# A change to a kernel

A Trainium2 kernel in raw Bass for eight cores. Each change is traced through the code before it is run; then its result is given, and at the end why.

## The inputs

From the reference program:

~~~python
D_MODEL = 2048
BATCH = 8
SEQ = 2048
DEPTH = 1
DEC_BATCH = 16
DEC_SEQ = 2048
PAST_LEN = 128
D_MIX = 2048
ATTN_HEADS = 8
ATTN_KV_HEADS = 2
ATTN_HEAD_DIM = 128
ATTN_WIDTH = ATTN_HEADS * ATTN_HEAD_DIM
KV_WIDTH = ATTN_KV_HEADS * ATTN_HEAD_DIM
MLSTM_HEADS = 4
MLSTM_QK_DIM = 128
MLSTM_V_DIM = 256
MLSTM_QK_WIDTH = MLSTM_HEADS * MLSTM_QK_DIM
MLSTM_WIDTH = MLSTM_HEADS * MLSTM_V_DIM
N_GATE_COLS = 4 * MLSTM_HEADS
GRID_W = 64
ROPE_THETA = 10000.0
Q_BLOCK = 128
CHUNK = 128
EPS = 1e-6
IN_SPLITS = (ATTN_WIDTH, KV_WIDTH, KV_WIDTH, ATTN_WIDTH,
             MLSTM_QK_WIDTH, MLSTM_QK_WIDTH, MLSTM_WIDTH, MLSTM_WIDTH, MLSTM_WIDTH,
             N_GATE_COLS)
D_IN_PROJ = ATTN_WIDTH + 2 * KV_WIDTH + ATTN_WIDTH + 2 * MLSTM_QK_WIDTH + 3 * MLSTM_WIDTH + N_GATE_COLS
kernel_name = "hymba_attn_mlstm_bidir_encoder"
def setup_inputs(seed: int = 0) -> dict:
    key = jax.random.key(seed)
    ks = jax.random.split(key, 9)
    x_prompt = jax.random.normal(ks[0], (BATCH, SEQ, D_MODEL), jnp.float32)
    x_sample = jax.random.normal(ks[1], (DEC_BATCH, DEC_SEQ, D_MODEL), jnp.float32)
    norm_g = 1.0 + 0.02 * jax.random.normal(ks[2], (DEPTH, D_MODEL), jnp.float32)
    w_in = jax.random.normal(ks[3], (DEPTH, D_MODEL, D_IN_PROJ), jnp.float32) * (D_MODEL ** -0.5)
    fb = jnp.linspace(3.0, 6.0, MLSTM_HEADS, dtype=jnp.float32)
    zb = jnp.zeros((MLSTM_HEADS,), jnp.float32)
    gate_base = jnp.concatenate([zb, fb, zb, fb])
    b_gates = gate_base[None, :] + 0.1 * jax.random.normal(ks[4], (DEPTH, N_GATE_COLS), jnp.float32)
    q_norm_g = 1.0 + 0.02 * jax.random.normal(ks[5], (DEPTH, ATTN_HEAD_DIM), jnp.float32)
    k_norm_g = 1.0 + 0.02 * jax.random.normal(ks[6], (DEPTH, ATTN_HEAD_DIM), jnp.float32)
    mlstm_norm_g = 1.0 + 0.02 * jax.random.normal(ks[7], (DEPTH, MLSTM_WIDTH), jnp.float32)
    w_out = jax.random.normal(ks[8], (DEPTH, D_MIX, D_MODEL), jnp.float32) * (D_MIX ** -0.5)
    return {"x_prompt": x_prompt, "x_sample": x_sample, "norm_g": norm_g, "w_in": w_in,
            "b_gates": b_gates, "q_norm_g": q_norm_g, "k_norm_g": k_norm_g,
            "mlstm_norm_g": mlstm_norm_g, "w_out": w_out}
~~~

## The kernel

This version passes the check below. Parts that the changes do not touch are left out, as marked.

~~~python
import numpy as np
from contextlib import ExitStack
import ml_dtypes
import concourse.bass as bass
import concourse.mybir as mybir
from concourse.bass_utils import run_bass_kernel_spmd
F32 = mybir.dt.float32
BF16 = mybir.dt.bfloat16
ALU = mybir.AluOpType
AF = mybir.ActivationFunctionType
AX = mybir.AxisListType
D = 2048
SEQ = 2048
NT = SEQ // 128
KC = D // 128
# ... lines 16 to 33 left out
    for nm, (src, cols) in W_TILES.items():
# ... lines 35 to 68 left out
def build_program(nseq=SEQ_PER_CORE):
    nc = bass.Bass("TRN2", target_bir_lowering=False)
    def din(name, shape, dt=F32):
        return nc.dram_tensor(name, shape, dt, kind="ExternalInput").ap()
# ... lines 73 to 84 left out
    y = nc.dram_tensor("y", [nseq, SEQ, D], F32, kind="ExternalOutput").ap()
    wd = {nm: nc.dram_tensor("wd_" + nm, [128, KC, n], BF16, kind="Internal").ap() for nm, n in wcols.items() if nm != 'G'}
    xnd = nc.dram_tensor("xnd", [SEQ, D], BF16, kind="Internal").ap()
    with ExitStack() as es:
        pe, act, dve, pool, sp = nc.tensor, nc.scalar, nc.vector, nc.gpsimd, nc.sync
        def sb(name, shape, dt):
# ... lines 91 to 97 stand in the diff
        cb = sb("cb", [128, 384], BF16)
        ccol = sb("ccol", [128, 1], F32)
        gcol = sb("gcol", [128, KC], F32)
        gqk = sb("gqk", [128, 3, 128], F32)
        biasb = sb("biasb", [128, 16], F32)
        Wg = sb("Wg", [128, KC, 32], BF16)
# ... lines 104 to 113 left out
        def bank(i):
            return PP[i // 2][:, 512 * (i % 2):512 * (i % 2) + 512]
        def bankb(i):
            return PP[i // 2].bitcast(BF16)[:, 1024 * (i % 2):1024 * (i % 2) + 1024]
        def csl(c):
            return slice(c * 128, (c + 1) * 128)
        mixflat = mixT[:, :, :].rearrange("p k t -> p (k t)")
        arflat = arena[:, :]
        def carve(region, off, shape, dt):
            n = int(np.prod(shape[1:]))
            nb = n * (4 if dt == F32 else 2)
            base, size = (arflat, ARENA) if region == 'ar' else (mixflat, 65536)
            assert off % 4 == 0 and off + nb <= size, (region, off, nb)
            v = base[:, off // 2:(off + nb) // 2]
            if dt == F32:
                v = v.bitcast(F32)
            if len(shape) == 3:
                v = v.rearrange("p (a b) -> p a b", a=shape[1])
            return v
        xin = [carve('ar', 8192 * i, [128, D], F32) for i in range(3)] + [carve('mx', 8192 * i, [128, D], F32) for i in range(2)]
# ... lines 134 to 140 stand in the diff
        NPT = 6
        PT = [carve('ar', o, [128, 1024], BF16) for o in (0, 2048, 4096, 6144, 24576, 26624)]
        zb = [carve('ar', 12352 + 1024 * i, [128, 256], F32) for i in range(8)]
        zp = [carve('mx', o + 1024 * i, [128, 256], F32) for o in (20480, 53248) for i in range(4)]
        zpair = [carve('mx', o, [128, 512], F32) for o in (20480, 22528, 53248, 55296)]
        obf = [carve('ar', o, [128, 4, 128], BF16) for o in (28672, 29696, 22528, 23552)]
# ... lines 147 to 163 left out
        Csb = carve('ar', 8224, [128, NT - 1, 257], BF16)
        kxf = carve('ar', 16128, [128, NT - 1, 128], BF16)
        kxb = [carve('ar', 19968 + 256 * i, [128, 128], BF16) for i in range(4)]
        Pm = [[carve('ar', 20992 + 512 * i + 256 * d, [128, 128], BF16) for d in range(2)] for i in range(2)]
        Csf = [carve('ar', 22016 + 768 * i, [128, 257], BF16) for i in range(2)]
        ob = [carve('ar', 23552 + 512 * i, [128, 256], BF16) for i in range(2)]
# ... lines 170 to 176 stand in the diff
        w_ = {nm: sem("w_" + nm) for nm in wcols if nm != 'G'}
# ... lines 178 to 184 stand in the diff
        ld_res = [sem("ld_res%d" % i) for i in range(4)]
        st_y = [sem("st_y%d" % i) for i in range(4)]
        p_xt, p_q, p_qx, p_z, p_sc, p_pv, p_pa, p_g = (sem("p_" + n) for n in ("xt", "q", "qx", "z", "sc", "pv", "pa", "g"))
        p_qk, p_c0, p_v, p_kx, p_st, p_fr, p_nu, p_oz, p_ot, p_o = (sem("p_" + n) for n in ("qk", "c0", "v", "kx", "st", "fr", "nu", "oz", "ot", "o"))
        a_ss, a_xs, a_qs, a_th, a_ex, a_g, a_mq, a_v, a_h, a_oz, a_os, a_mx = (
            sem("a_" + n) for n in ("ss", "xs", "qs", "th", "ex", "g", "mq", "v", "h", "oz", "os", "mx"))
        d_rl, d_xs, d_hT, d_xg, d_t1, d_rq, d_ta, d_qx, d_z, d_r4, d_n4, d_r5, d_n5 = (
            sem("d_" + n) for n in ("rl", "xs", "hT", "xg", "t1", "rq", "ta", "qx", "z", "r4", "n4", "r5", "n5"))
        d_g, d_mk, d_kx, d_ub, d_pm, d_uf, d_mx, d_dn, d_hr, d_h, d_so, d_sz, d_rm, d_ob, d_y, d_hX, d_w = (
            sem("d_" + n) for n in ("g", "mk", "kx", "ub", "pm", "uf", "mx", "dn", "hr", "h", "so", "sz", "rm", "ob", "y", "hX", "w"))
        g_rs, g_t2, g_rq, g_qr, g_two, g_one, g_csb, g_csf, g_rm, g_w = (
            sem("g_" + n) for n in ("rs", "t2", "rq", "qr", "two", "one", "csb", "csf", "rm", "w"))
        def vq(s, p, T):
            return 64 * s + 16 * p + T + 1
        def vz(s, p, T):
            return 64 * s + 16 * p + T + 1
        def vt(s, t):
            return 256 * s + t + 1
# ... lines 203 to 210 left out
        def vh(s, h, c):
            return 64 * s + 16 * h + c + 1
# ... lines 213 to 216 left out
        def vst(s, h, c):
            return 60 * s + 15 * h + 16 - c
# ... lines 219 to 238 left out
        def wslot(nm, s):
            i, c0, c1 = slot(nm, s)
            return WR[i][:, :, c0:c1]
# ... lines 242 to 293 left out
        def at(s, t, kind):
            return [(p, T, b) for k, p, T, b in ready.get((s, t), []) if k == kind]
# ... lines 296 to 301 left out
        def block_of(t):
            return t // 8 - 1 if t % 8 == 0 and t >= 8 else None
        G1, G2, G3, GT = 205, 209, 213, 192
# ... lines 305 to 314 stand in the diff
            ring = {6: None, 7: None}
            def x_transpose(T):
                for half in range(2):
                    if half == 0:
                        pe.wait_ge(a_xs, vp(0, T))
                    else:
                        pe.wait_ge(d_xs, vp(0, T))
                    if T > 0:
                        pe.wait_ge(d_hT, 2 * T - 1 + half)
# ... lines 324 to 326 left out
            def q_unit(s, p, T, b):
                nh = nheads(p)
                ncol = 512 if nh == 3 else 256
                W = wslot(qname(p), s)
                if T == 0:
                    pe.wait_ge(weights_in(qname(p), s), vw(qname(p), s))
                if p == 0:
                    if s == 0:
                        pe.wait_ge(d_hT, 2 * T + 2)
                    elif T == 0:
                        pe.wait_ge(d_hX, 16 * s)
                        pe.wait_ge(d_y, 64 * s)
# ... lines 339 to 345 stand in the diff
            def z_unit(s, p, T, b, half=0):
                W = wslot('Z%d' % p, s)
# ... lines 348 to 354 stand in the diff
                    yield
            def q_transpose(s, T):
                tp = bankb(2)[:, 0:384].rearrange("p (h e) -> p h e", h=3)
                pe.wait_ge(g_qr, vq(s, 0, T))
# ... lines 359 to 411 left out
            def values(s, t):
# ... lines 413 to 429 left out
                m.then_inc(p_pv, 1)
            def gate_products(s, t):
                pg = bank(7)
                if 2 <= t - GT < 10:
                    i = t - GT - 2
                    if i == 0:
                        pe.wait_ge(g_w, 1)
                        pe.wait_ge(wp_['G'], 16)
                        was, pw, iw = ring[7]
                        if was == 'A':
                            pe.wait_ge(a_qs, vq(s, pw, iw))
                        else:
# ... lines 442 to 448 stand in the diff
                elif t == G1:
                    pe.wait_ge(d_g, vg(s, 1))
                    pe.wait_ge(c_f, 16 * s + 16)
                    for c in range(4):
                        m = pe.matmul(pg[:, csl(c)], Gsb[:, csl(c)], cfT[:, 0, :], start=True, stop=True)
                    m.then_inc(p_g, 1)
                elif t == G2:
# ... lines 456 to 460 left out
                    pe.matmul(pg[:, csl(3)], gt["gi"].rearrange("p t c -> p (t c)"), cfT[:, 0, :], start=True, stop=True).then_inc(p_g, 1)
                elif t == G3:
                    pe.wait_ge(d_g, vg(s, 13))
                    pe.matmul(pg[:, csl(0)], cfT[:, 1, :], diag, start=True, stop=True).then_inc(p_g, 1)
# ... lines 465 to 501 left out
            def out_transpose(s, h, c):
# ... lines 503 to 506 left out
                else:
                    pe.wait_ge(d_ub, vst(s, h, 1))
# ... lines 509 to 511 left out
            def states(s, h):
                W = wslot('QKV%d' % h, s)
                pe.wait_ge(weights_in('QKV%d' % h, s), vw('QKV%d' % h, s))
                for tb in (3, 2, 1, 0):
                    for which in range(2):
                        b = 1 - which
                        if tb < 3:
                            if which == 0:
# ... lines 520 to 522 left out
                        elif h == 0:
                            pe.wait_ge(a_ex, vt(s, 255))
# ... lines 525 to 531 stand in the diff
                    for c in range(4 * tb + 3, 4 * tb - 1, -1):
                        i = 15 - c
                        if c == 0:
                            pe.wait_ge(a_v, vh(s, h, 13))
                            pe.wait_ge(a_mq, 16 * s + 4 * h + 4)
                            pe.matmul(bank(7)[:, 0:128], kTm[:, csl(0)], qTm[:, csl(0)], start=True, stop=True).then_inc(p_c0, 1)
                        b = (6, 7, 2, 3)[i % 4]
                        if i >= 4:
                            pe.wait_ge(a_v, vh(s, h, i - 4))
                        elif h == 0:
                            pe.wait_ge(d_z, vz(s, 3, 15))
                            pe.wait_ge(d_g, vg(s, 14))
                        else:
# ... lines 545 to 551 stand in the diff
                        elif h > 0:
                            pe.wait_ge(d_uf, vu(s, h - 1, 14))
# ... lines 554 to 556 left out
                        pe.transpose(bankb(4)[:, 0:128], kTm[:, csl(c)], identb).then_inc(p_kx, 1)
                        if c + 2 < NT:
                            state_b(s, h, c + 2)
            def front(s, h, c):
                if c == 1:
                    pe.wait_ge(d_kx, vh(s, h, 15))
                else:
                    pe.wait_ge(d_uf, vu(s, h, c - 2))
                pe.matmul(bank(4)[:, 0:128], kTm[:, csl(c)], qTm[:, csl(c)], start=True, stop=True)
                pe.matmul(bank(4)[:, 128:385], kxf[:, c - 1, :], vext[:, c - 1, :], start=True, stop=True).then_inc(p_fr, 1)
            def numer(s, h, c):
                i = c % 2
                pe.wait_ge(d_pm, vh(s, h, c))
                if c >= 2:
                    pe.wait_ge(d_h, vh(s, h, c - 2))
                else:
                    pe.wait_ge(a_v, vh(s, h, 15))
                if c > 0:
                    pe.wait_ge(g_csf, vu(s, h, c - 1))
                else:
                    pe.wait_ge(g_csb, vst(s, h, 1))
# ... lines 578 to 584 left out
            def outputs(s, h):
                W = wslot('OZ%d' % h, s)
                pe.wait_ge(weights_in('OZ%d' % h, s), vw('OZ%d' % h, s))
                for c in range(NT):
                    b = 6 + c % 2
                    if 0 < c < NT - 1:
                        front(s, h, c + 1)
                    if c > 0:
# ... lines 593 to 608 stand in the diff
                        numer(s, h, 0)
            def project(s):
                for k in range(64):
                    nb, T = divmod(k, NT)
                    W = wslot('OUT%d' % nb, s)
                    if T == 0:
                        pe.wait_ge(weights_in('OUT%d' % nb, s), vw('OUT%d' % nb, s))
                    if k == 0:
                        for i in range(4):
                            pe.wait_ge(ld_mx[i], 128 * (s + 1))
# ... lines 619 to 637 left out
        def scalar_program():
            def x_square(s, T, src, junk):
                b = T % 2
                if s == 0:
                    act.wait_ge(ld_x[T % 5], 16 * (T // 5 + 1))
# ... lines 643 to 655 stand in the diff
            def x_scale(s, T, src, dst):
                b = T % 2
                act.wait_ge(g_rs, vp(s, T))
                act.wait_ge(a_ss, vp(s, T))
                act.activation(dst[:, 0:1024], src[:, 0:1024], AF.Copy, scale=st[:, 4 + b:5 + b]).then_inc(a_xs, 1)
            def q_square(s, p, T, b):
# ... lines 662 to 664 left out
                act.wait_ge(d_xg, vq(s, p, T))
                if vq(s, p, T) > 2:
                    act.wait_ge(d_rq, vq(s, p, T) - 2)
# ... lines 668 to 680 left out
            def z_tanh(s, p, T, b):
                act.wait_ge(p_z, vz(s, p, T))
                if T >= 8 and not early(s, p, T - 8):
                    act.wait_ge(d_n5, vb(s, 8 * p + 2 * (T // 4) - 3))
                elif T < 8 and p > 0:
                    act.wait_ge(d_n5, vb(s, 8 * p + 2 * (T // 4) - 3))
                act.activation(zt(s, p, T), bank(b)[:, 0:256], AF.Tanh, scale=0.5).then_inc(a_th, 1)
            def early_tanh(T):
                act.wait_ge(p_z, vz(0, 0, T + 1))
                act.activation(zpair[T // 2], bank(6 + T // 2 % 2), AF.Tanh, scale=0.5).then_inc(a_th, 2)
            def first_pass(s):
# ... lines 692 to 697 left out
                for T in range(NT):
                    if s == 0 and T + 2 < NT:
                        x_scale(0, T + 2, xin[(T + 2) % 5], xn0[(T + 2) % 3])
                    if s == 0 and T + 3 < NT:
                        x_square(0, T + 3, xin[(T + 3) % 5], xn0[T % 3])
                    if s == 0 and T in (8, 12):
# ... lines 704 to 709 stand in the diff
                    if 0 <= t < 256:
                        act.wait_ge(p_sc, vt(s, t))
# ... lines 712 to 722 stand in the diff
                        act.wait_ge(a_g, 5 * s + 1)
                        act.activation(lf, lf, AF.Ln, bias=1.0).then_inc(a_g, 1)
# ... lines 725 to 731 left out
                        act.wait_ge(d_g, vg(s, 32))
                        act.activation(thr[:, :, :].rearrange("p t c -> p (t c)"), tA, AF.Exp, scale=-1.0).then_inc(a_g, 1)
# ... lines 734 to 762 stand in the diff
                        i = (c - 1) % 2
                        act.wait_ge(d_so, vh(s, h, c - 1))
# ... lines 765 to 779 left out
                    if c < NT:
                        i = c % 2
                        act.wait_ge(p_oz, vh(s, h, c))
# ... lines 783 to 793 left out
        def vector_program():
            def x_var(s, T):
                b = T % 2
                dve.wait_ge(a_ss, vp(s, T))
                if vp(s, T) > 2:
                    dve.wait_ge(g_rs, vp(s, T) - 2)
                dve.tensor_scalar(st[:, 2 + b:3 + b], st[:, b:b + 1], 1.0 / D, EPS, ALU.mult, ALU.add).then_inc(d_rl, 1)
            def x_scale(s, T, src, dst):
                b = T % 2
                dve.wait_ge(g_rs, vp(s, T))
                dve.wait_ge(a_ss, vp(s, T))
                dve.tensor_scalar(dst[:, 1024:2048], src[:, 1024:2048], st[:, 4 + b:5 + b], None, ALU.mult).then_inc(d_xs, 1)
            def x_evict(T):
# ... lines 807 to 813 stand in the diff
                dve.wait_ge(p_q, vq(s, p, T))
                if vq(s, p, T) > 2:
                    dve.wait_ge(g_t2, vq(s, p, T) - 2)
                    dve.wait_ge(d_t1, vq(s, p, T) - 2)
                dve.tensor_tensor(xg[r][:, 0:nh, :], bank(b)[:, 0:nh * 128].rearrange("p (h e) -> p h e", h=nh), gqk[:, 0:nh, :],
                                  ALU.mult).then_inc(d_xg, 1)
            def q_cos(s, p, T):
                nh, r = nheads(p), T % 2
                dve.wait_ge(d_xg, vq(s, p, T))
                dve.wait_ge(ld_rope[r], vrope(s, p, T))
                if vq(s, p, T) > 2:
                    dve.wait_ge(g_qr, vq(s, p, T) - 2)
                dve.tensor_tensor(t1[r][:, 0:nh, :], xg[r][:, 0:nh, :], tab[r][:, 0:1, :].to_broadcast([128, nh, 128]),
                                  ALU.mult).then_inc(d_t1, 1)
            def q_sum(s, p, T):
                nh, r = nheads(p), T % 2
                dve.wait_ge(a_qs, vq(s, p, T))
                if vq(s, p, T) > 2:
                    dve.wait_ge(g_rq, vq(s, p, T) - 2)
                dve.tensor_scalar(st[:, 24 + 4 * r:24 + 4 * r + nh], st[:, 8 + 4 * r:8 + 4 * r + nh], 1.0 / 128, EPS,
                                  ALU.mult, ALU.add).then_inc(d_rq, 1)
# ... lines 835 to 895 left out
            def gate_steps(s, t):
                gi, lf, bb, gbc, imx, Mx, tA = (gt[n] for n in gnames)
                pg = bank(7)
# ... lines 899 to 959 left out
            def attention(s):
                for t in range(-1, 258):
# ... lines 962 to 982 left out
                    for p, T, b in at(s, t, 'Z'):
# ... lines 984 to 986 left out
                        block_end(s, block_of(t - 1))
            def state_b(s, h, c):
# ... lines 989 to 994 stand in the diff
                else:
                    dve.wait_ge(g_csb, vst(s, h, c + 1))
                    dve.wait_ge(d_ub, vst(s, h, c + 1))
                    dve.scalar_tensor_tensor(Ub, Ub, lam[:, c, 4 + h:5 + h], pd, ALU.mult, ALU.add).then_inc(d_ub, 1)
            def masks(s, h, c, src):
                for d in range(2):
                    v = dve.scalar_tensor_tensor(Pm[c % 2][d], src, eX[:, c, 4 * d + h:4 * d + h + 1], maskb[d], ALU.mult, ALU.mult)
                v.then_inc(d_pm, 1)
            def pre_var(s, h, tb, place):
                T = pre(s, h, tb, place)
                if T is not None:
                    x_var(s + 1, T)
# ... lines 1007 to 1017 stand in the diff
                        i = 15 - c
                        if c == 0:
                            dve.wait_ge(p_c0, 4 * s + h + 1)
                            masks(s, h, 0, bank(7)[:, 0:128])
                        tp = bankb(4)[:, 0:128]
                        dve.wait_ge(p_kx, vh(s, h, i))
                        if c < NT - 4:
                            dve.wait_ge(p_st, vst(s, h, c + 4))
                        if c > 0:
                            v = dve.tensor_scalar(kxb[c % 4], tp, eXl[:, c, 4 + h:5 + h], None, ALU.mult)
                        if c < NT - 1:
                            v = dve.tensor_scalar(kxf[:, c, :], tp, eXl[:, c, h:h + 1], None, ALU.mult)
# ... lines 1030 to 1035 stand in the diff
                            pre_scale(s, h, tb, 1)
                state_b(s, h, 1)
            def state_f(s, h, c):
                pd = bank(4)[:, 128:385]
# ... lines 1040 to 1043 left out
                else:
                    dve.wait_ge(d_uf, vu(s, h, c - 1))
                    dve.scalar_tensor_tensor(Uf, Uf, lam[:, c, h:h + 1], pd, ALU.mult, ALU.add).then_inc(d_uf, 1)
            def outputs(s, h):
                for c in range(NT + 1):
# ... lines 1049 to 1075 left out
                    if c > 0:
                        i = (c - 1) % 2
                        dve.wait_ge(a_os, vh(s, h, c - 1))
                        dve.tensor_scalar(st[:, 66 + i:67 + i], st[:, 64 + i:65 + i], 1.0 / 64, 16.0 * EPS, ALU.mult, ALU.add).then_inc(d_rm, 1)
                    if c < NT:
# ... lines 1081 to 1083 left out
                        dve.scalar_tensor_tensor(hA[i], PP[i][:, 512:768], st[:, 61 + 12 * i:62 + 12 * i], hA[i], ALU.mult, ALU.add).then_inc(d_h, 1)
                    if c > 0:
# ... lines 1086 to 1088 left out
                        dve.scalar_tensor_tensor(ob[i], soz[i][:, 0:256], st[:, 68 + i:69 + i], soz[i][:, 256:512],
                                                 ALU.mult, ALU.mult).then_inc(d_ob, 1)
            def project(s):
                for k in range(64):
                    b = k % 4
                    dve.wait_ge(p_o, 64 * s + k + 1)
                    dve.wait_ge(ld_res[b], 16 * (16 * s + k // 4 + 1))
                    if 16 * s + k // 4 > 0:
                        dve.wait_ge(st_y[b], 16 * (16 * s + k // 4))
# ... lines 1098 to 1105 stand in the diff
                attention(s)
                for h in range(4):
                    states(s, h)
                    outputs(s, h)
                project(s)
        def gpsimd_program():
            def x_root(s, T):
                b = T % 2
                pool.wait_ge(d_rl, vp(s, T))
                if vp(s, T) > 2:
                    pool.wait_ge(a_xs, vp(s, T) - 2)
                    pool.wait_ge(d_xs, vp(s, T) - 2)
                pool.tensor_tensor(st[:, 4 + b:5 + b], st[:, 2 + b:3 + b], nhalf, ALU.pow).then_inc(g_rs, 1)
            def q_sin(s, p, T):
                nh, r = nheads(p), T % 2
                xrot = xg[r][:, 0:nh, :].rearrange("p h (r f e) -> p (h r) f e", r=2, f=2)[:, :, ::-1, :]
                pool.wait_ge(d_xg, vq(s, p, T))
                pool.wait_ge(ld_rope[r], vrope(s, p, T))
                if vq(s, p, T) > 2:
                    pool.wait_ge(d_ta, vq(s, p, T) - 2)
# ... lines 1126 to 1138 left out
            def load(nm):
                pool.dma_start(out=wslot(nm, 0), in_=wsrc[nm]).then_inc(wp_[nm], 16)
# ... lines 1141 to 1143 left out
            def first_pass(s):
# ... lines 1145 to 1150 left out
                for T in range(NT):
                    if s == 0 and T + 3 < NT:
                        x_root(0, T + 3)
                    if s == 0 and T == 3:
                        pool.wait_ge(g_w, 1)
                        pool.dma_start(out=Wg[:, :, 0:16], in_=wsrc['G']).then_inc(wp_['G'], 16)
                    q_sin(s, 0, T)
                    q_root(s, 0, T)
            def loads(t):
                if t == 12:
                    pool.wait_ge(p_q, vq(0, 0, 15))
                    saved('AB0')
                    load('AB2')
# ... lines 1164 to 1174 stand in the diff
                if t == 64 + 53:
                    pool.wait_ge(p_q, vq(0, 2, 15))
# ... lines 1177 to 1183 stand in the diff
                    load('QKV0')
            def attention(s):
                for t in range(-1, 260):
# ... lines 1187 to 1192 left out
                    if t == 2:
                        pool.wait_ge(p_sc, vt(s, 0))
# ... lines 1195 to 1203 left out
            def keep_state_b(s, h, c):
                pool.wait_ge(d_ub, vst(s, h, c))
                pool.tensor_copy(Csb[:, c - 1, :], Ub).then_inc(g_csb, 1)
            def states(s, h):
                if h == 0:
                    pool.wait_ge(p_pv, vt(s, 255))
                    pool.memset(vext[:, :, 256:257], 1.0).then_inc(g_one, 1)
                if s == 0:
                    if h == 0:
                        pool.wait_ge(p_z, vz(0, 3, 15))
                        saved('A3')
                        saved('Z3')
                    else:
                        pool.wait_ge(p_oz, vh(0, h - 1, 15))
                        saved('OZ%d' % (h - 1))
# ... lines 1219 to 1228 stand in the diff
            def outputs(s, h):
                pool.wait_ge(ld_mx[2], 128 * (s + 1))
                if s == 0 and h < 3:
                    pool.wait_ge(p_v, vh(0, h, 15))
                    saved('QKV%d' % h)
                    load('QKV%d' % (h + 1))
                for c in range(NT + 1):
                    if c + 1 < NT:
# ... lines 1237 to 1245 left out
            pool.memset(Wg[:, :, :], 0.0).then_inc(g_w, 1)
# ... lines 1247 to 1257 left out
        def sync_program():
# ... lines 1259 to 1280 left out
            def load(nm, s):
                sp.dma_start(out=wslot(nm, s), in_=wd[nm]).then_inc(w_[nm], 16)
            def save(nm):
                if nseq > 1:
                    sp.wait_ge(wp_[nm], 16)
                    sp.dma_start(out=wd[nm], in_=wslot(nm, 0)).then_inc(w_[nm], 16)
            def first_pass(s):
                if s == 0:
                    sp.dma_start(out=ccol[:], in_=c_col[:]).then_inc(c_a, 16)
                    sp.dma_start(out=cb[:], in_=c_bf[:]).then_inc(c_a, 16)
                    sp.dma_start(out=gcol[:], in_=norm_g[:]).then_inc(c_a, 16)
# ... lines 1292 to 1300 left out
                    sp.wait_ge(wp_['AB0'], 16)
                    for T in range(3, 7):
                        x_load(T)
                else:
                    sp.wait_ge(p_o, 64 * s)
                    load('Z0', s)
                    load('A1', s)
                for T in range(NT):
# ... lines 1309 to 1335 stand in the diff
                sp.dma_start(out=mixT[:, 2 * p + hh, 512 * qb:512 * qb + 512].rearrange("p (q e) -> p q e", q=4),
                             in_=obf[b % 4].rearrange("p q e -> p (q e)"), transpose=True).then_inc(ld_mx[b % 4], 16)
            def attention(s):
                for t in range(-1, 260):
# ... lines 1340 to 1345 left out
                    for p, T, b in at(s, t - 2, 'A'):
                        if t - 2 >= 0:
                            rope_after(s, p, T)
                    for p, T, b in at(s, t - 3, 'A'):
                        if t - 3 >= 0:
# ... lines 1351 to 1378 stand in the diff
                        sp.wait_ge(p_z, vz(s, 3, 15))
                    else:
                        sp.wait_ge(p_oz, vh(s, h - 1, 15))
                    load('OZ%d' % h, s)
                elif h > 0:
# ... lines 1384 to 1389 left out
            def outputs(s, h):
                if h == 3:
                    sp.wait_ge(p_v, vh(s, 3, 15))
                    sp.wait_ge(wp_['OUT0'], 16)
                    if s == 0 and nseq > 1:
                        sp.wait_ge(w_['QKV3'], 16)
                    load('OUT0', s)
                elif s > 0:
                    sp.wait_ge(p_v, vh(s, h, 15))
# ... lines 1399 to 1404 stand in the diff
            def project(s):
                sp.wait_ge(p_oz, vh(s, 3, 15))
                sp.wait_ge(wp_['OUT1'], 16)
                if s == 0 and nseq > 1:
                    sp.wait_ge(w_['OZ3'], 16)
# ... lines 1410 to 1415 left out
                for k in range(64):
                    nb, T = divmod(k, NT)
                    if T == 0 and nb in (1, 2):
                        sp.wait_ge(p_o, 64 * s + k)
                        sp.wait_ge(wp_['OUT%d' % (nb + 1)], 16)
                        load('OUT%d' % (nb + 1), s)
# ... lines 1422 to 1432 stand in the diff
                        sp.dma_start(out=tab[1], in_=c_rope[1]).then_inc(ld_rope[1], 16)
                    sp.wait_ge(d_y, 64 * s + k + 1)
                    sp.dma_start(out=y[s, csl(T), 512 * nb:512 * nb + 512], in_=ysb[k % 4]).then_inc(st_y[k % 4], 16)
# ... lines 1436 to 1444 left out
            for b in range(4):
                sp.wait_ge(st_y[b], 256 * nseq)
# ... lines 1447 to 1482 left out
~~~

## The check

Each version is built for the chip and then run in the instruction-level simulator with its race detector on. The run must end, and the outputs must be finite and agree with the reference within bounds. A version can fail by a data race, a semaphore race, a deadlock, NaN or inf, wrong values, a read of memory that it has not written, or a refusal by the build. The simulator fills memory that was never written with NaN and refuses most reads of bytes that still belong to an earlier tile.

## Change 1, to the kernel above

~~~diff
--- before.py
+++ after.py
@@ -91,7 +91,7 @@
             return es.enter_context(nc.sbuf_tensor(name, shape, dt))
         def sem(name):
             return es.enter_context(nc.semaphore(name))
-        hT = sb("hT", [128, KC, SEQ], BF16)
+        hT = sb("hT", [128, NT, KC, 128], BF16)
         mixT = sb("mixT", [128, KC, SEQ], BF16)
         WR = [sb("WR%d" % i, [128, KC, 512], BF16) for i in range(2)]
         arena = sb("arena", [128, ARENA // 2], BF16)
@@ -134,7 +134,7 @@
         xn0 = [carve('ar', 24576 + 4096 * i, [128, D], BF16) for i in range(2)] + [carve('mx', 16384, [128, D], BF16)]
         PA = PP[2].bitcast(BF16).rearrange("p (k e) -> p k e", k=KC)
         xf = [carve('mx', 49152 + 8192 * i, [128, D], F32) for i in range(2)]
-        xnm = carve('ar', 26624, [128, D], BF16)
+        xnm = [carve('ar', 23552 + 4096 * i, [128, D], BF16) for i in range(2)]
         qT = [carve('mx', 32768 + 8192 * i, [128, 2, SEQ], BF16) for i in range(2)]
         kT = [carve('mx', 49152 + 4096 * i, [128, SEQ], BF16) for i in range(2)]
         vx = [carve(*o, [128, NT, 129], BF16) for o in (('mx', 57344), ('ar', 8192))]
@@ -170,7 +170,7 @@
         soz = [carve('ar', 24576 + 2048 * i, [128, 512], F32) for i in range(2)]
         hA = [carve('ar', 28672 + 1024 * i, [128, 256], F32) for i in range(2)]
         Uf = carve('ar', 39936, [128, 257], F32)
-        Ub = carve('ar', 24576, [128, 257], F32)
+        Ub = carve('ar', 22016, [128, 257], F32)
         xres = [carve('ar', 30720 + 2048 * i, [128, 512], F32) for i in range(4)]
         ysb = [carve('ar', 2048 * i, [128, 512], F32) for i in range(4)]
         wp_ = {nm: sem("wp_" + nm) for nm in wcols}
@@ -178,7 +178,7 @@
         c_a, c_b, c_f = sem("c_a"), sem("c_b"), sem("c_f")
         ld_x = [sem("ld_x%d" % i) for i in range(5)]
         ld_xf = [sem("ld_xf%d" % i) for i in range(2)]
-        st_xn, ld_hT = sem("st_xn"), [sem("ld_hT%d" % i) for i in range(4)]
+        st_xn, ld_hT = [sem("st_xn%d" % i) for i in range(2)], [sem("ld_hT%d" % i) for i in range(4)]
         ld_rope = [sem("ld_rope%d" % i) for i in range(2)]
         ld_qx = [sem("ld_qx%d" % i) for i in range(4)]
         ld_mx = [sem("ld_mx%d" % i) for i in range(4)]
@@ -305,10 +305,9 @@
         def pre(s, h, tb, place):
             if s + 1 >= nseq or h == 3:
                 return None
-            order = [(3, 1)] if h == 0 else []
-            for k in (2, 1, 0) if h == 0 else (3, 2, 1, 0):
-                order += [(k, 0), (k, 1)] if k == 2 or (h == 0 and k == 1) else [(k, 0)]
-            return (0, 6, 11)[h] + order.index((tb, place)) if (tb, place) in order else None
+            order = ([(3, 0), (2, 0), (2, 1), (1, 0), (0, 0)], [(3, 0), (2, 0), (2, 1), (1, 0), (1, 1), (0, 0)],
+                     [(3, 0), (3, 1), (2, 0), (1, 0), (0, 0)])[h]
+            return (0, 5, 11)[h] + order.index((tb, place)) if (tb, place) in order else None
         def vp(s, T):
             return 16 * s + T + 1
         def tensor_program():
@@ -339,7 +338,7 @@
                     if T >= 3:
                         pe.wait_ge(a_qs, vq(s, 0, T - 3))
                 for kc in range(KC):
-                    m = pe.matmul(bank(b)[:, 0:ncol], hT[:, kc, csl(T)], W[:, kc, 0:ncol], start=(kc == 0), stop=(kc == KC - 1))
+                    m = pe.matmul(bank(b)[:, 0:ncol], hT[:, T, kc, :], W[:, kc, 0:ncol], start=(kc == 0), stop=(kc == KC - 1))
                     if kc == KC - 1:
                         m.then_inc(p_q, 1)
                     yield
@@ -348,7 +347,7 @@
                 if T == 0:
                     pe.wait_ge(weights_in('Z%d' % p, s), vw('Z%d' % p, s))
                 for kc in range(KC):
-                    m = pe.matmul(bank(b)[:, 256 * half:256 * half + 256], hT[:, kc, csl(T)], W[:, kc, :],
+                    m = pe.matmul(bank(b)[:, 256 * half:256 * half + 256], hT[:, T, kc, :], W[:, kc, :],
                                   start=(kc == 0), stop=(kc == KC - 1))
                     if kc == KC - 1:
                         m.then_inc(p_z, 1)
@@ -442,7 +441,7 @@
                             pe.wait_ge(d_z, vz(s, pw, iw))
                     for kc in range(2 * i, 2 * i + 2):
                         for j in range(4):
-                            m = pe.matmul(pg[32 * j:32 * j + 32, :], Wg[:, kc, :], hT[:, kc, 512 * j:512 * j + 512],
+                            m = pe.matmul(pg[32 * j:32 * j + 32, :], Wg[:, kc, :], hT[:, 4 * j:4 * j + 4, kc, :],
                                           start=(kc == 0), stop=(kc == KC - 1), tile_position=(0, 32 * j))
                     if i == 7:
                         m.then_inc(p_g, 1)
@@ -525,7 +524,7 @@
                         else:
                             pe.wait_ge(d_h, vh(s, h - 1, 14))
                         for kc in range(KC):
-                            m = pe.matmul(bank(b), W[:, kc, csl(which)], hT[:, kc, 512 * tb:512 * tb + 512], start=(kc == 0), stop=(kc == KC - 1))
+                            m = pe.matmul(bank(b), W[:, kc, csl(which)], hT[:, 4 * tb:4 * tb + 4, kc, :], start=(kc == 0), stop=(kc == KC - 1))
                         m.then_inc(p_qk, 1)
                         if tb == 3 and h > 0:
                             out_transpose(s, h - 1, 14 + which)
@@ -545,7 +544,7 @@
                             pe.wait_ge(d_h, vh(s, h - 1, 15))
                             pe.wait_ge(d_sz, vh(s, h - 1, 14 + i if i < 2 else 15))
                         for kc in range(KC):
-                            m = pe.matmul(bank(b)[:, 0:256], hT[:, kc, csl(c)], W[:, kc, 256:512], start=(kc == 0), stop=(kc == KC - 1))
+                            m = pe.matmul(bank(b)[:, 0:256], hT[:, c, kc, :], W[:, kc, 256:512], start=(kc == 0), stop=(kc == KC - 1))
                         m.then_inc(p_v, 1)
                         if i > 0:
                             pe.wait_ge(d_kx, vh(s, h, i - 1))
@@ -593,16 +592,18 @@
                         numer(s, h, c)
                     if c >= 2:
                         pe.wait_ge(d_sz, vh(s, h, c - 2))
+                    elif c == 1:
+                        pe.wait_ge(a_v, vh(s, h, 13))
+                        pe.wait_ge(d_pm, vh(s, h, 0))
                     else:
-                        pe.wait_ge(a_v, vh(s, h, 15))
-                        pe.wait_ge(d_pm, vh(s, h, 0))
+                        pe.wait_ge(a_v, vh(s, h, 12))
                     for kc in range(KC):
-                        m = pe.matmul(bank(b), hT[:, kc, csl(c)], W[:, kc, :], start=(kc == 0), stop=(kc == KC - 1))
+                        m = pe.matmul(bank(b), hT[:, c, kc, :], W[:, kc, :], start=(kc == 0), stop=(kc == KC - 1))
                         if c == 0 and kc == 3:
                             state_b(s, h, 1)
                         if c == 0 and kc == 7:
                             front(s, h, 1)
-                        if c >= 2 and kc == 3:
+                        if c >= 2 and kc == (11 if c == 2 else 3):
                             out_transpose(s, h, c - 2)
                     m.then_inc(p_oz, 1)
                     if c == 0:
@@ -643,13 +644,15 @@
                     if T >= 3:
                         act.wait_ge(p_xt, 2 * (T - 2))
                 else:
-                    act.wait_ge(ld_xf[b], 16 * (8 * (s - 1) + T // 2 + 1))
-                    if T > 0:
-                        act.wait_ge(st_xn, 16 * (16 * (s - 1) + T))
-                    else:
+                    act.wait_ge(ld_xf[1 - b], 16 * (8 * (s - 1) + T // 2 + 1))
+                    if T > 1:
+                        act.wait_ge(st_xn[1 - b], 16 * (8 * (s - 1) + T // 2))
+                    elif T == 0:
                         act.wait_ge(ld_mx[0], 128 * s)
                         act.wait_ge(ld_mx[1], 128 * s)
-                        act.wait_ge(p_pv, vt(s - 1, 255))
+                        act.wait_ge(p_pv, vt(s - 1, 251))
+                    else:
+                        act.wait_ge(ld_mx[3], 128 * s)
                 if vp(s, T) > 2:
                     act.wait_ge(d_rl, vp(s, T) - 2)
                 act.activation(junk, src, AF.Square, accum_out=st[:, b:b + 1]).then_inc(a_ss, 1)
@@ -704,6 +707,32 @@
                         for i in range(2):
                             early_tanh(T - 8 + 2 * i)
                     q_square(s, 0, T, (0, 1, 3)[T % 3])
+            def load(nm, s):
+                act.dma_start(out=wslot(nm, s), in_=wd[nm]).then_inc(w_[nm], 16)
+            def save(nm):
+                if nseq > 1:
+                    act.wait_ge(wp_[nm], 16)
+                    act.dma_start(out=wd[nm], in_=wslot(nm, 0)).then_inc(w_[nm], 16)
+            def weights(s, t):
+                if s > 0:
+                    if t == 12:
+                        act.wait_ge(p_q, vq(s, 0, 15))
+                        load('AB2', s)
+                    elif t == 47:
+                        act.wait_ge(p_q, vq(s, 1, 15))
+                        load('Z1', s)
+                    elif t == 56:
+                        act.wait_ge(p_z, vz(s, 0, 15))
+                        load('Z2', s)
+                    elif t == 64 + 53:
+                        act.wait_ge(p_q, vq(s, 2, 15))
+                        load('A3', s)
+                        load('Z3', s)
+                    elif t == 128 + 57:
+                        act.wait_ge(p_z, vz(s, 2, 15))
+                        load('QKV0', s)
+                elif t in (3, 16, 24, 42, 72, 84, 135, 150, 215):
+                    save(('AB0', 'A1', 'Z0', 'AB2', 'Z1', 'Z2', 'A3', 'Z3', 'QKV0')[(3, 16, 24, 42, 72, 84, 135, 150, 215).index(t)])
             def attention(s):
                 lf, tA = gt["lf"].rearrange("p t c -> p (t c)"), gt["tA"].rearrange("p t c -> p (t c)")
                 for t in range(-1, 257):
@@ -712,11 +741,12 @@
                         if t >= NPT:
                             act.wait_ge(p_pv, vt(s, t - NPT))
                         act.activation(PT[t % NPT], spair[t % 2][:, 0:1024], AF.Exp, scale=128.0 ** -0.5).then_inc(a_ex, 1)
-                    for p, T, b in at(s, t, 'Z'):
-                        z_tanh(s, p, T, b)
                     for p, T, b in at(s, t - 1 if t >= 0 else -1, 'A'):
                         if t != 0:
                             q_square(s, p, T, b)
+                    for p, T, b in at(s, t, 'Z'):
+                        z_tanh(s, p, T, b)
+                    weights(s, t)
                     if t == GT + 15:
                         act.wait_ge(d_g, vg(s, 7))
                         act.activation(lf, lf, AF.Exp, scale=-1.0).then_inc(a_g, 1)
@@ -734,29 +764,30 @@
             def pre_square(s, h, tb, place):
                 T = pre(s, h, tb, place)
                 if T is not None:
-                    x_square(s + 1, T, xf[T % 2], xnm)
+                    x_square(s + 1, T, xf[1 - T % 2], xnm[1 - T % 2])
             def pre_scale(s, h, tb, place):
                 T = pre(s, h, tb, place)
                 if T is not None:
-                    x_scale(s + 1, T, xf[T % 2], xnm)
+                    x_scale(s + 1, T, xf[1 - T % 2], xnm[1 - T % 2])
             def states(s, h):
                 for tb in (3, 2, 1, 0):
                     pre_square(s, h, tb, 0)
                     act.wait_ge(p_qk, 32 * s + 8 * h + 2 * (3 - tb) + 1)
                     act.activation(qTm[:, 512 * tb:512 * tb + 512], bank(1), AF.Copy, scale=128.0 ** -0.5).then_inc(a_mq, 1)
-                    pre_scale(s, h, tb, 0)
                     for c in range(4 * tb + 3, 4 * tb - 1, -1):
                         i = 15 - c
                         b = (6, 7, 2, 3)[i % 4]
                         act.wait_ge(p_v, vh(s, h, i))
                         act.copy(vext[:, c, 0:256], bank(b)[:, 0:256]).then_inc(a_v, 1)
                         if i % 4 == 1:
+                            pre_scale(s, h, tb, 0)
                             pre_square(s, h, tb, 1)
                         if i % 4 == 3:
                             pre_scale(s, h, tb, 1)
             def outputs(s, h):
                 if s + 1 < nseq and h < 3:
-                    act.wait_ge(st_xn, 16 * (16 * s + (6, 11, 16)[h]))
+                    for i in range(2):
+                        act.wait_ge(st_xn[i], 16 * (8 * s + ((2, 3), (5, 6), (8, 8))[h][i]))
                 act.wait_ge(ld_mx[3], 128 * (s + 1))
                 for c in range(NT + 2):
                     if 1 <= c <= NT:
@@ -807,7 +838,7 @@
                 for half in range(2):
                     ks = slice(8 * half, 8 * half + 8)
                     dve.wait_ge(p_xt, 2 * T + half + 1)
-                    dve.tensor_tensor(hT[:, ks, csl(T)], PA[:, ks, :], gcol[:, ks].unsqueeze(2).to_broadcast([128, 8, 128]),
+                    dve.tensor_tensor(hT[:, T, ks, :], PA[:, ks, :], gcol[:, ks].unsqueeze(2).to_broadcast([128, 8, 128]),
                                       ALU.mult).then_inc(d_hT, 1)
             def q_gain(s, p, T, b):
                 nh, r = nheads(p), T % 2
@@ -989,6 +1020,8 @@
                 pd = bank(5)[:, 0:257]
                 dve.wait_ge(p_st, vst(s, h, c))
                 if c == NT - 1:
+                    if h == 0:
+                        dve.wait_ge(ld_mx[2], 128 * (s + 1))
                     if s + h > 0:
                         dve.wait_ge(g_csb, vst(s, h, c) - 1)
                     dve.tensor_copy(Ub, pd).then_inc(d_ub, 1)
@@ -1007,11 +1040,9 @@
             def pre_scale(s, h, tb, place):
                 T = pre(s, h, tb, place)
                 if T is not None:
-                    x_scale(s + 1, T, xf[T % 2], xnm)
+                    x_scale(s + 1, T, xf[1 - T % 2], xnm[1 - T % 2])
             def states(s, h):
                 for tb in (3, 2, 1, 0):
-                    pre_var(s, h, tb, 0)
-                    pre_scale(s, h, tb, 0)
                     dve.wait_ge(p_qk, 32 * s + 8 * h + 2 * (3 - tb) + 2)
                     dve.tensor_copy(kTm[:, 512 * tb:512 * tb + 512], bank(0)).then_inc(d_mk, 1)
                     for c in range(4 * tb + 3, 4 * tb - 1, -1):
@@ -1030,6 +1061,10 @@
                         v.then_inc(d_kx, 1)
                         if c + 2 < NT:
                             state_b(s, h, c + 2)
+                        if i % 4 == 0:
+                            pre_var(s, h, tb, 0)
+                        if i % 4 == 1:
+                            pre_scale(s, h, tb, 0)
                         if i % 4 == 2:
                             pre_var(s, h, tb, 1)
                         if i % 4 == 3:
@@ -1098,8 +1133,10 @@
                     dve.tensor_tensor(ysb[b], bank(b), xres[b], ALU.add).then_inc(d_y, 1)
                     if s + 1 < nseq and k >= 8 and (k - 8) % 3 == 0 and k < 8 + 3 * KC:
                         kc = (k - 8) // 3
-                        dve.wait_ge(ld_hT[kc % 4], 16 * (4 * s + kc // 4 + 1))
-                        dve.tensor_scalar(hT[:, kc, :], hT[:, kc, :], gcol[:, kc:kc + 1], None, ALU.mult).then_inc(d_hX, 1)
+                        if kc == 0:
+                            for i in range(4):
+                                dve.wait_ge(ld_hT[i], 64 * (s + 1))
+                        dve.tensor_scalar(hT[:, :, kc, :], hT[:, :, kc, :], gcol[:, kc:kc + 1], None, ALU.mult).then_inc(d_hX, 1)
             dve.memset(st[:, 81:82], 0.0).then_inc(d_w, 1)
             for s in range(nseq):
                 first_pass(s)
@@ -1164,11 +1201,11 @@
                 if t in (24, 36, 78, 92):
                     nm = 'OUT%d' % (24, 36, 78, 92).index(t)
                     pool.dma_start(out=wd[nm], in_=wsrc[nm]).then_inc(wp_[nm], 16)
-                if t == 48:
+                if t == 47:
                     pool.wait_ge(p_q, vq(0, 1, 15))
                     saved('A1')
                     load('Z1')
-                if t == 57:
+                if t == 56:
                     pool.wait_ge(p_z, vz(0, 0, 15))
                     saved('Z0')
                     load('Z2')
@@ -1177,7 +1214,7 @@
                     saved('AB2')
                     load('A3')
                     load('Z3')
-                if t == 128 + 58:
+                if t == 128 + 57:
                     pool.wait_ge(p_z, vz(0, 2, 15))
                     saved('Z1')
                     saved('Z2')
@@ -1219,10 +1256,10 @@
                     load('OZ%d' % h)
                 for i in range(NT):
                     tb = 3 - i // 4
+                    if 15 - i + 2 < NT:
+                        keep_state_b(s, h, 17 - i)
                     if i % 4 == 0 and pre(s, h, tb, 0) is not None:
                         x_root(s + 1, pre(s, h, tb, 0))
-                    if 15 - i + 2 < NT:
-                        keep_state_b(s, h, 17 - i)
                     if i % 4 == 2 and pre(s, h, tb, 1) is not None:
                         x_root(s + 1, pre(s, h, tb, 1))
                 keep_state_b(s, h, 1)
@@ -1309,27 +1346,16 @@
                     if s == 0 and T + 7 < NT:
                         x_load(T + 7)
                     rope_after(s, 0, T)
-            def weights(s, t):
-                if s > 0:
-                    if t == 12:
-                        sp.wait_ge(p_q, vq(s, 0, 15))
-                        load('AB2', s)
-                    elif t == 48:
-                        sp.wait_ge(p_q, vq(s, 1, 15))
-                        load('Z1', s)
-                    elif t == 57:
-                        sp.wait_ge(p_z, vz(s, 0, 15))
-                        load('Z2', s)
-                    elif t == 64 + 53:
-                        sp.wait_ge(p_q, vq(s, 2, 15))
-                        load('A3', s)
-                        load('Z3', s)
-                    elif t == 128 + 58:
-                        sp.wait_ge(p_z, vz(s, 2, 15))
-                        load('QKV0', s)
-                else:
-                    for nm in {2: ('AB0',), 18: ('A1',), 26: ('Z0',), 38: ('AB2',), 72: ('Z1',), 84: ('Z2',), 135: ('A3',), 150: ('Z3',), 215: ('QKV0',)}.get(t, ()):
-                        save(nm)
+            def pre_load(s, T):
+                if T == 0:
+                    sp.wait_ge(p_pv, vt(s, 127))
+                elif T == 1:
+                    sp.wait_ge(p_pv, vt(s, 255))
+                elif T < NT:
+                    sp.wait_ge(a_xs, vp(s + 1, T - 2))
+                    sp.wait_ge(d_xs, vp(s + 1, T - 2))
+                if T < NT:
+                    sp.dma_start(out=xf[1 - T % 2], in_=x[s + 1, csl(T), :]).then_inc(ld_xf[1 - T % 2], 16)
             def mix_turn(s, b):
                 p, hh, qb, _ = where(8 * b)
                 sp.wait_ge(d_n5, vb(s, b))
@@ -1351,28 +1377,20 @@
                             q_turn(s, p, T)
                     if block_of(t - 3) is not None:
                         mix_turn(s, block_of(t - 3))
-                    weights(s, t)
                     if t == 192:
                         sp.wait_ge(p_sc, vt(s, 191))
                         sp.dma_start(out=cfT, in_=c_f32[:]).then_inc(c_f, 16)
-            def pre_load(s, T):
-                if T < 2:
-                    sp.wait_ge(p_pv, vt(s, 255))
-                elif T < NT:
-                    sp.wait_ge(a_xs, vp(s + 1, T - 2))
-                    sp.wait_ge(d_xs, vp(s + 1, T - 2))
-                if T < NT:
-                    sp.dma_start(out=xf[T % 2], in_=x[s + 1, csl(T), :]).then_inc(ld_xf[T % 2], 16)
+                    if t == 200 and s + 1 < nseq:
+                        pre_load(s, 0)
             def pre_store(s, h, tb, place):
                 T = pre(s, h, tb, place)
                 if T is not None:
                     sp.wait_ge(a_xs, vp(s + 1, T))
                     sp.wait_ge(d_xs, vp(s + 1, T))
-                    sp.dma_start(out=xnd[csl(T), :], in_=xnm).then_inc(st_xn, 16)
+                    sp.dma_start(out=xnd[csl(T), :], in_=xnm[1 - T % 2]).then_inc(st_xn[1 - T % 2], 16)
                     pre_load(s, T + 2)
             def states(s, h):
                 if h == 0 and s + 1 < nseq:
-                    pre_load(s, 0)
                     pre_load(s, 1)
                 if s > 0:
                     if h == 0:
@@ -1399,6 +1417,12 @@
                     load('QKV%d' % (h + 1), s)
                 if s == 0 and h > 0:
                     save('OZ%d' % h)
+                if h == 3 and s + 1 < nseq:
+                    for i in range(2):
+                        sp.wait_ge(st_xn[i], 128 * (s + 1))
+                    for T in range(NT):
+                        sp.wait_ge(p_oz, vh(s, 3, T))
+                        sp.dma_start(out=hT[:, T, :, :], in_=xnd[csl(T), :], transpose=True).then_inc(ld_hT[T % 4], 16)
             def res_load(s, k):
                 nb, T = divmod(k, NT)
                 sp.dma_start(out=xres[k % 4], in_=x[s, csl(T), 512 * nb:512 * nb + 512]).then_inc(ld_res[k % 4], 16)
@@ -1422,11 +1446,6 @@
                     if k == 48 and s + 1 < nseq:
                         sp.wait_ge(p_o, 64 * s + 48)
                         load('AB0', s + 1)
-                    if s + 1 < nseq and k % 3 == 0 and k < 3 * KC:
-                        kc = k // 3
-                        if kc == 0:
-                            sp.wait_ge(st_xn, 16 * 16 * (s + 1))
-                        sp.dma_start(out=hT[:, kc, :], in_=xnd[:, csl(kc)], transpose=True).then_inc(ld_hT[kc % 4], 16)
                     if s + 1 < nseq and k == 4:
                         sp.wait_ge(g_csf, vu(s, 3, 14))
                         sp.dma_start(out=tab[0], in_=c_rope[0]).then_inc(ld_rope[0], 16)
~~~

### Trace

1. Hunks in order.
- `hT` becomes [128, NT, KC, 128], same bytes.
- `xnm` becomes two buffers at ar 23552 and 27648. `Ub` moves to ar 22016. `st_xn` becomes two semaphores.
- `pre` gets orders of 5, 6 and 5 tokens tiles.
- PE: `hT` indices change; `outputs` waits on `a_v` 12 for c=0 and on `a_v` 13 plus `d_pm` for c=1; `out_transpose(0)` moves to kc 11.
- ACT: new waits in `x_square`, weight DMAs in the attention loop, `q_square` before `z_tanh`, moved `pre_scale`, two `st_xn` waits.
- DVE: `state_b` waits `ld_mx[2]`; `pre_var`/`pre_scale` move; `hT` scaling waits all `ld_hT`.
- Pool: loads at 47, 56, 185; `keep_state_b` before `x_root`.
- SP: weights removed, `pre_load(s, 0)` at t=200, transposes moved into `outputs(s, 3)`.

2. Does the `hT` layout agree everywhere? `x_evict` writes `hT[:, T, ks, :]`; q, z, v and oz read `hT[:, T, kc, :]`; the gate and qk products read `hT[:, 4 * tb:4 * tb + 4, kc, :]`, 4×128 = 512 columns, token 128·T+e in order. The partition step stays dim 0. The moving operand is now three-dimensional against a flat 512-column output; the element counts agree. The Trainium skill does not state the builder's shape comparison. The transpose `out=hT[:, T, :, :], in_=xnd[csl(T), :]` has the form of the existing `mix_turn` one: [p, q, e] from [e, q·p], here q=16, 2-byte, SBUF destination.

3. Are those transposes ordered? T waits `p_oz` vh(s,3,T), the last matmul reading `hT[:, T]`; QKV3 matmuls precede it on PE. `st_xn[i]` ≥ 128(s+1) means all 8 stores of each parity. DVE waits each `ld_hT` at 64(s+1): four DMAs of 16, the full total, so unordered completions cannot satisfy it early. Nothing PE needs for head 3 sits behind these waits on SP, since the residual loads belong to `project`. All transposes still issue from SP, so the two-stream corruption in the Trainium skill's DMA page does not arise; ACT adds plain copies only.

4. `pre` counts: h=0 gives T 0–4, h=1 gives 5–10, h=2 gives 11–15. Index 1−T%2: buffer 0 takes odd T, buffer 1 even. After h=0: odd 2, even 3; after h=1: 5 and 6; after h=2: 8 and 8. These match `((2, 3), (5, 6), (8, 8))`. In `x_square`, T=2 waits `st_xn[1]` ≥ 16(8(s−1)+1), the store of T=0; T=15 waits for seven odd stores. `ld_xf[1-b]` at 8(s−1)+T//2+1 also fits.

5. `xnm[1]` spans 27648–31744, over PT[5]'s tail, obf[0], obf[1] (28672–30720). T=0 waits `ld_mx[0]`, `ld_mx[1]` and `p_pv` at 251; 251%6=5 is PT[5]'s last use and 250 PT[4]'s, so the smaller number is enough. `xnm[0]` spans 23552–27648, over obf[3]; T=1 waits `ld_mx[3]`. The bytes 30720–31744 are new; `xn0[1]` (28672–32768) and `xres` in `project` hold them too, and any other holders are in left-out lines.

6. Does head 1's first square (T=5, `xnm[0]`) overwrite `ob` (23552–24576) while PE still transposes columns 14 and 15 inside `states(s, 1)`? ACT's `outputs` runs `range(NT + 2)`, whose trips past c=15 serve the eviction of out-transposed columns; their body is left out. That loop precedes ACT's `states(s, 1)`, and an eviction must follow the PE transpose. DVE's half of `xnm` follows `a_ss`. In the other direction ACT waits for every store before writing `soz`; DVE's `ob` writes follow `a_os`.

7. `Ub` now spans 22016–23044, over obf[2] (22528–23552) and Csf (22016–22530, 22784–23298). obf[2] is closed by `dve.wait_ge(ld_mx[2], 128 * (s + 1))`. The previous head's PE reads of Csf are closed by `p_st` of c=15: matmuls complete in program order, as the Trainium skill's TensorE page says. Within a head Pool reads Ub in `keep_state_b(s, h, 1)` and then writes Csf. Could that write pass the read? Both are Pool instructions on the same partitions, and each Q7 core is strict FIFO over its own 16 partitions, so the hazard across different cores does not apply. DVE's last Ub write was already awaited through `d_ub`. Whether the printed-out Pool waits also name it is in left-out lines.

8. States rhythm, i=4 of head 0: ACT squares at the top of tb=2; DVE does `state_b(13)`, then `pre_var`; Pool does `keep_state_b(13)`, then `x_root`; at i=5 ACT and DVE scale. Pool's `keep_state_b(13)` needs `d_ub` posted before DVE's `pre_var`, so the swap on Pool fits. At place 1: square at i%4=1, variance and root at 2, scale at 3. No wait points forward.

9. `pre_load(s, 0)` at t=200 fills xf[1], mx 57344–65536, over vx[0] (57344–61472). `p_pv` at 127 ends the first key/value head, whose vx[0] this is; head pairs 2 and 3 use vx[1]. xf[0] (kT, zpair) still waits 255. T≥2 waits both scales of T−2. mixT rows of heads 2 and 3 are written only after the last scale.

10. PE `outputs`: bank 6 was last filled at i=12, bank 7 at i=13 and by the c=0 product. c=0 waits `a_v` 12; c=1 waits `a_v` 13 and `d_pm`(0), the reader of that product. `numer` still waits `a_v` 15 for c<2. Moving `out_transpose(0)` later on PE only relaxes it.

11. ACT now blocks on weight waits. At t=47 it waits `p_q` vq(s,1,15) after exp(47), earlier q squares and the Z tanhs; at 56 and 185 on `p_z`. PE can go on with what exp(t) gives, and a unit's bank depends on earlier units already evicted. The finish times come from the left-out `ready` table; a unit finishing far later would hang, but nothing printed shows one. Saves: AB0 at 3 before Pool's 12, A1 at 16 before 47, Z0 at 24 before 56, AB2 at 42 before 117, Z1/Z2 at 72/84 before 185; each save's `wp_` load starts earlier (Z1 47→72, QKV0 185→215). `w_` increments from ACT and SP for one name are separated by Pool's `saved`.

12. No failure is shown. The riskiest accesses are Ub over Csf, closed by `p_st` and Pool's order, and `xnm[0]` over `ob`, closed by ACT's order after its evictions. What remains in doubt is the new ACT waits and any unseen holders of 30720–31744. The forecast is a pass.

Verdict before the run: it passes the check (chance of passing: 75 in 100).

### Result

The version failed with a data race.

~~~text
RaceCondition: Single-core race (core 0)
READ(arena) without proper synchronization with prior op WRITE(arena) which is Activation instruction #585, but this READ is only synchronized with Activation instructions through #584.
Prior Instruction I-33897 : ACT TensorCopy out=[dt.bfloat16@arena_set:[[20608, 128], [1, 256]]] in=[dt.float32@PP1_set+512:[[1024, 128], [1, 256]]]  update:S[a_v]++1
Current Instruction I-6396 :  PE Matmult out=[dt.float32@PP2_set+128:[[1024, 128], [1, 257]]] in=[dt.bfloat16@arena_set:[[20608, 128], [1, 257]], dt.bfloat16@arena_set+8064:[[20608, 128], [1, 128]]] start_tensor_calc=True stop_tensor_calc=True tile_size=(128, 128) tile_position=(0, 0)  update:S[p_fr]++1
~~~

## Trying a fix

The racing write is `act.copy(vext[:, c, 0:256], ...)` for c=0: i=15 takes bank 3, which is `PP1_set+512`, and posts `a_v`. The read is the second product of `front(s, h, 1)`: `kxf[:, 0, :]` starts at byte 16128, element 8064, beside `vext[:, 0, :]`, and posts `p_fr`. PE issues it at c=0, kc=7 of `outputs`. The old wait on `a_v` for i=15 stood before it; change 1 lowered that wait to i=12. `front` waits only `d_kx`, a DVE count, while `numer`, with its `a_v` wait, comes after the c=0 loop. Synchronization through #584 is likely i=14, from the left-out `state_b`. A repair must supply i=15 before this read; placing it in `front` keeps the early projection. `numer` already has its wait.

~~~diff
--- before.py
+++ after.py
@@ -560,4 +560,5 @@
                 if c == 1:
                     pe.wait_ge(d_kx, vh(s, h, 15))
+                    pe.wait_ge(a_v, vh(s, h, 15))
                 else:
                     pe.wait_ge(d_uf, vu(s, h, c - 2))
~~~

The added wait covers the copy of chunk 0, and later fronts read older chunks or follow it on PE. It cannot close a cycle: the i=15 copy needs `p_v` of i=15, which PE posts in `states`, and the version before the change waited for the same count earlier still. The remaining risk is a second fault behind the first: `state_b(s, h, 1)` if its left-out waits differ, the holders of bytes 30720–31744, or the weight waits on ACT. Chance of passing: 80 in 100.

The patched version failed with a data race.

~~~text
RaceCondition: Single-core race (core 0)
WRITE(arena) without proper synchronization with prior op READ(arena) which is Pool instruction #251, but this WRITE is only synchronized with Pool instructions through #250.
Prior Instruction I-52151 :  PL TensorCopy out=[dt.bfloat16@arena_set+4112:[[20608, 128], [1, 257]]] in=[dt.float32@arena_set+5504:[[10304, 128], [1, 257]]]  update:S[g_csb]++1
Current Instruction I-52157 :  PL TensorCopy out=[dt.bfloat16@arena_set+11392:[[20608, 128], [1, 257]]] in=[dt.float32@arena_set+9984:[[10304, 128], [1, 257]]]  update:S[g_csf]++1
~~~

### A second try, on top of the first

The run shows the first fault gone; one that it hid now appears. The prior operation is Pool's `keep_state_b(s, h, 1)`: element 4112 is byte 8224, `Csb[0]`, and its fp32 input at 5504 is byte 22016, the `Ub` that change 1 moved. The current one writes bf16 element 11392, byte 22784, `Csf[1]`, from `Uf` at 39936. `Ub` runs to 23044, so the two share 260 bytes. Trace step 7 took Pool's program order as enough, but the check counts synchronization only through Pool #250 and the read is #251. The repair must make Pool wait for `g_csb` at `vst(s, h, 1)` before either `Csf` write; the start of Pool's `outputs` covers both. `Ub` rewrites already wait for the previous head's `g_csb` and `p_st`.

~~~diff
--- before.py
+++ after.py
@@ -1267,4 +1267,5 @@
             def outputs(s, h):
                 pool.wait_ge(ld_mx[2], 128 * (s + 1))
+                pool.wait_ge(g_csb, vst(s, h, 1))
                 if s == 0 and h < 3:
                     pool.wait_ge(p_v, vh(0, h, 15))
~~~

`vst(s, h, 1)` is 60s+15h+15, exactly the count after the head's last `keep_state_b`, which Pool has issued by then, so the wait cannot hang and covers the flagged read for every head. The next head's increment comes after it on Pool. What remains is unseen: later heads' tiles over `ob`, the next sequence's `hT` transposes, and the ACT weight waits, none of which this run has shown clean to the end. Chance of passing: 77 in 100.

The patched version passed the check.

The patched version passed the check; it was not run on a chip. The `front` wait cures the `vext` race and keeps the earlier c=0 projection. The `g_csb` wait supplies the order that the check asks for; on a chip it is likely more than same-core order needs. It gives up Pool's freedom to start `outputs` before its last `Ub` copy has completed. That wait could also close Pool's `states`. Try 1 guessed at the left-out `state_b`. Try 2 places both `Csf` writes in Pool's `outputs`, whose lines for them are left out; the message shows only the write to `Csf[1]`.

## Why change 1 failed

A wait may be lowered only if every later access that the old count covered keeps its order with the accesses that it depends on. Before the change, the c=0 wait in `outputs` protected bank 6 and `front`'s read of `vext` alike. Engines run in parallel and meet only through semaphores, so a chip was exposed too and PE could read old values; how often was not measured.

The second fault has its own rule: the check does not take program order on Pool as completion, so a Pool write over bytes that an earlier Pool instruction reads needs a wait that covers that instruction's completion, here one on its count, or an explicit drain. Before the change `Ub` and `Csf` shared no bytes. On a chip each Q7 core works through its own 16 partitions in order, so this overlap was likely harmless there.

The trace in hindsight. Step 10 went wrong. It tested "c=0 waits `a_v` 12; c=1 waits `a_v` 13 and `d_pm`(0)" only against banks 6 and 7, and then leaned on "`numer` still waits `a_v` 15 for c<2". In the printed loop `front(s, h, 1)` is issued at `kc == 7`, before `numer(s, h, 0)`.

Three printed places decide it: `front`'s operand `vext[:, c - 1, :]`, ACT's `act.copy(vext[:, c, 0:256], ...)`, and DVE's `dve.wait_ge(p_kx, vh(s, h, i))`, which, like the `p_c0` wait above it, names only a PE count. Some of PE's lines before `p_kx` are left out; the message, which counts ACT only through #584, confirms that `d_kx` carries no order with ACT's i=15 copy.

Step 7 found the second overlap, `Ub` over `Csf`, but closed it with Pool's order. Its account of the cores speaks for a chip; the second run refuted it for the check. The missing question was which wait names `g_csb` at `vst(s, h, 1)` before Pool's `Csf` writes.

Step 12 listed `Ub` over `Csf` among the riskiest accesses but called it closed, left out the `vext` read, and forecast a pass. The doubts that it kept, the ACT waits and bytes 30720–31744, raised no fault in the patched version's run.

To carry over. When a semaphore wait is lowered to a smaller count, list every later instruction on that engine that was covered by the old count, including helpers called inside the following loop, and check each access that it depends on against the waits that remain. When a buffer moves, look for an order with each earlier access of the bytes that it now shares, accesses by the same engine included; on Pool, program order alone did not satisfy the check.
